# A change to a kernel

A Trainium2 kernel in raw Bass for eight cores. Each change is traced through the code before it is run; then its result is given, and at the end why.

## The inputs

From the reference program:

~~~python
D_MODEL = 1024
BATCH = 8
SEQ = 2048
DEPTH = 1
DEC_BATCH = 128
DEC_SEQ = 8
PAST_LEN = 16384
MIX_WIDTH = D_MODEL
RET_HEADS = 4
RET_DK = (MIX_WIDTH // 2) // RET_HEADS
RET_DV = RET_DK
RET_W = RET_HEADS * RET_DK
HG_HEADS = 4
HG_DK = (MIX_WIDTH - RET_W) // HG_HEADS
HG_DV = HG_DK
HG_W = HG_HEADS * HG_DK
IN_COLS = 4 * RET_W + 4 * HG_W
D_FF = 4 * D_MODEL
CHUNK = 64
ROPE_BASE = 10000.0
NORM_EPS = 1e-6
def setup_inputs(seed: int = 0) -> dict:
    key = jax.random.key(seed)
    ks = jax.random.split(key, 16)
    f32 = jnp.float32
    nrm = lambda k, shape, s: jax.random.normal(k, shape, f32) * s
    return {
        "x_prompt": nrm(ks[0], (BATCH, SEQ, D_MODEL), 1.0),
        "x_sample": nrm(ks[1], (DEC_BATCH, DEC_SEQ, D_MODEL), 1.0),
        "state_ret": nrm(ks[2], (DEPTH, DEC_BATCH, RET_HEADS, RET_DK, RET_DV), 0.3),
        "state_hgrn": nrm(ks[3], (DEPTH, DEC_BATCH, HG_HEADS, HG_DK, HG_DV), 0.3),
        "norm_mix_w": 1.0 + nrm(ks[4], (DEPTH, D_MODEL), 0.02),
        "w_in": nrm(ks[5], (DEPTH, D_MODEL, IN_COLS), D_MODEL ** -0.5),
        "ret_norm_w": 1.0 + nrm(ks[6], (DEPTH, RET_DV), 0.02),
        "hgrn_norm_w": 1.0 + nrm(ks[7], (DEPTH, HG_DV), 0.02),
        "lb_logits": nrm(ks[8], (DEPTH + 1, HG_W), 0.5),
        "w_out": nrm(ks[9], (DEPTH, MIX_WIDTH, D_MODEL), MIX_WIDTH ** -0.5),
        "norm_ffn_w": 1.0 + nrm(ks[10], (DEPTH, D_MODEL), 0.02),
        "w_up": nrm(ks[11], (DEPTH, D_MODEL, D_FF), D_MODEL ** -0.5),
        "w_down": nrm(ks[12], (DEPTH, D_FF, D_MODEL), D_FF ** -0.5),
        "final_norm_w": 1.0 + nrm(ks[13], (D_MODEL,), 0.02),
    }
~~~

## The kernel

This version passes the check below. Parts that the changes do not touch are left out, as marked.

~~~python
import numpy as np
import ml_dtypes
from contextlib import ExitStack
import concourse.bass as bass
import concourse.mybir as mybir
from concourse.bass_utils import run_bass_kernel_spmd
F32 = mybir.dt.float32
BF16 = mybir.dt.bfloat16
AF = mybir.ActivationFunctionType
ALU = mybir.AluOpType
AX = mybir.AxisListType
NCORES = 8
NT = 17
D = 1024
DFF = 4096
EPS = 1e-6
SCALE = 128.0 ** -0.5
GAM = [1.0 - 2.0 ** (-5.0 - h) for h in range(4)]
ROW = 2048
GAP = 64
SBUF_BASE = 16640
SBUF_END = 229344
CB_ORDER = (5, 4, 3, 7, 0, 1, 2, 6)
LOAD_ORDER = (5, 4, 0, 1, 2, 6, 3, 7)
CAST_ACT = (5, 7, 9, 11, 13)
BLOCKS = [[0, 1, 2], [3, 4, 5], [6, 7, 8], [9, 10, 11], [12, 13, 14], [15, 16]]
NB = len(BLOCKS)
NPIECE = 16 * NB
NR = 6
SAMPLE = (1, 2, 3, 4)
class Places:
    def __init__(self, nc, at):
        self.nc = nc
        self.at = at
    def __call__(self, name, shape, dtype):
        n = 4 if dtype == F32 else 2
        for s in shape:
            n *= s
        t = self.nc.alloc_sbuf_tensor_at(name, [128] + list(shape), dtype, offset=self.at)
        self.at += (n + 63) // 64 * 64
        assert self.at <= SBUF_END, (name, self.at)
        return t[tuple(slice(None) for _ in range(len(shape) + 1))]
def bc_mid(ap2, n):
    return ap2.unsqueeze(1).broadcast_to([128, n, ap2.shape[1]])
def bc_last(ap2, n):
    return ap2.unsqueeze(2).broadcast_to([128, ap2.shape[1], n])
def heads(ap2):
    return ap2.rearrange("p (h d) -> p h d", h=4)
def build_nc():
    nc = bass.Bass("TRN2", target_bir_lowering=False)
    def din(name, shape, dt=F32):
        return nc.dram_tensor(name, list(shape), dt, kind="ExternalInput").ap()
    def dout(name, shape, dt=F32):
        return nc.dram_tensor(name, list(shape), dt, kind="ExternalOutput").ap()
# ... lines 55 to 76 left out
    wu_s = nc.dram_tensor("wu_s", [8, 128, 8, 512], BF16, kind="Internal").ap()
    wd_s = nc.dram_tensor("wd_s", [8, 128, 4, 1024], BF16, kind="Internal").ap()
    wo_s = nc.dram_tensor("wo_s", [128, 8, 1024], BF16, kind="Internal").ap()
    with ExitStack() as ctx:
        A = Places(nc, SBUF_BASE)
# ... lines 82 to 154 left out
        def q_of(j, h):
            return qtT[0][:, h, :] if j == 16 else qtP[j // 2 % 2][:, h, j % 2, :]
        def k_of(j, h):
            return ktT[:, h, :] if j == 16 else ktP[j // 2 % 2][:, h, j % 2, :]
        def half_heads(bufs, i):
            return bufs[i // 2 % 2][:, 2 * (i % 2):2 * (i % 2) + 2, :, :].rearrange("p h i t -> p (h i t)")
        A2 = Places(nc, at_ogT)
        S0f = [A2(f"S0f{k}", [8, 128], F32) for k in range(3)]
# ... lines 163 to 182 left out
        ps = [ctx.enter_context(nc.psum_tensor(f"ps{k}", [128, 512], F32))[:, :] for k in range(8)]
        def PS4(k):
            return heads(ps[k])
        def PST(k):
            return ps[k].bitcast(BF16).rearrange("p (k t) -> p k t", k=8)
        RING = (0, 1, 2)
        T0, T1, RA, RU, RO = 3, 4, 5, 6, 7
        def sem(name):
            return ctx.enter_context(nc.semaphore(name))
# ... lines 192 to 225 left out
        a_e2 = sem("a_e2")
        v_qtT = sem("v_qtT")
        v_ktT = sem("v_ktT")
        g_qrot = sem("g_qrot")
        g_ktm = sem("g_ktm")
# ... lines 231 to 309 left out
        NCST = 3
        FREE = {5: a_tanh, 4: a_silq, 3: a_gate, 7: a_gateh, 0: v_rotq, 1: v_rotk, 2: v_vp, 6: a_vph}
        ORDER = [(cb, i) for cb in LOAD_ORDER for i in range(2)]
        STEP = {}
# ... lines 314 to 324 left out
        EARLY = 6
        OP_BANKS = [[RING[(len(ORDER) + 2 * l + half) % 3] for half in range(2)] for l in range(3)]
        def up_bank(b, f):
            return (f + 2) % 6 if b in SAMPLE else f % 8
        def tr_bank(b, l):
            return (3, 5, 7)[l] if b == 0 else 7
        NEXT = ({0: (("out", 0),), 2: (("tr", 0), ("out", 1)), 4: (("tr", 1), ("out", 2)), 6: (("tr", 2),)},
                {1: (("out", 0),), 2: (("out", 1),), 3: (("tr", 0), ("out", 2)), 4: (("tr", 1),), 6: (("tr", 2),)})
        AFTER = ((1, 2, 3), (2, 3, 3))
        LATE = ((0, 0, 0), (0, 1, 1))
        block = ctx.enter_context(nc.Block())
        @block.sync
        def _(sp):
            def load_consts(pairs, done):
                for dst, src in pairs:
                    sp.dma_start(out=dst, in_=src).then_inc(done, 16)
            def load_x_mixer(i):
                if i >= 2:
                    sp.wait_ge(v_h, i - 1)
                sp.dma_start(out=xt[i % 2], in_=x[i]).then_inc(d_x[i % 2], 16)
            def load_win(n):
                if n >= 4:
                    done = [k for k in range(n - 3) if (k in CAST_ACT) == (n - 4 in CAST_ACT)]
                    sp.wait_ge(a_win if n - 4 in CAST_ACT else v_win, len(done))
                sp.dma_start(out=wf[n % 4], in_=w_in[LOAD_ORDER[n // 2], :, 4 * (n % 2):4 * (n % 2) + 4, :]).then_inc(d_wf[n % 4], 16)
            def load_cs(p):
                if p >= 2:
                    sp.wait_ge(v_rotk, 2 * p - 2)
                sp.dma_start(out=cs[p % 2], in_=cs_d[p]).then_inc(d_cs[p % 2], 16)
# ... lines 354 to 381 left out
            def load_state(u):
                h, half = u // 2 % 4, u % 2
                src = (sret, shg)[u // 8]
                if u >= 4:
                    sp.wait_ge(d_s1[u % 4], 16 * (u // 4))
                elif u == 3:
                    sp.wait_ge(d_st, 32)
                else:
                    sp.wait_ge(p_pm, 2 * u + 2)
                sp.dma_start(out=S0f[u % 4], in_=src[h, half]).then_inc(d_s0[u % 4], 16)
            def store_state(u):
                h, half = u // 2 % 4, u % 2
                dst = (srs, shs)[u // 8]
                if u < 8:
                    sp.wait_ge(a_s1, u + 1)
                else:
                    sp.wait_ge(v_s1, u - 7)
                sp.dma_start(out=dst[h, half], in_=S0f[u % 4]).then_inc(d_s1[u % 4], 16)
            def uses(b, l):
                return sum(len(BLOCKS[k]) > l for k in range(b % 2, b + 1, 2))
            def load_x(b, l):
                if l < len(BLOCKS[b]):
                    if b >= 2:
                        sp.wait_ge(d_y[b % 2][l], 16 * uses(b - 2, l))
                    sp.dma_start(out=Xb[b % 2][:, l, :], in_=x[BLOCKS[b][l]]).then_inc(d_xb[b % 2][l], 16)
            def store_y(b, l):
                if l < len(BLOCKS[b]):
                    sp.wait_ge(v_y, first[b] + l + 1)
                    sp.dma_start(out=y[BLOCKS[b][l]], in_=Xb[b % 2][:, l, :]).then_inc(d_y[b % 2][l], 16)
# ... lines 411 to 427 left out
            for n in range(NPIECE):
# ... lines 429 to 432 left out
                elif n == 5:
                    sp.wait_ge(p_hT, NT)
                    sp.wait_ge(v_ktT, NT)
                elif n == 8:
                    sp.wait_ge(d_std, 16 * 8)
# ... lines 438 to 474 left out
        def _(g):
# ... lines 476 to 487 left out
            def stage(n):
                if n < 8:
                    g.dma_start(out=wu_s[n].rearrange("p (a k) n -> p a (k n)", a=2), in_=w_up[n, :, :, 0:ROW]).then_inc(d_stu, 16)
                elif n == 8:
                    g.dma_start(out=wo_s.rearrange("p (a k) n -> p a (k n)", a=4), in_=w_out[:, :, 0:ROW]).then_inc(d_sto, 16)
                elif n < 17:
                    g.dma_start(out=wd_s[n - 9].rearrange("p (a f) n -> p a (f n)", a=2), in_=w_down[n - 9, :, :, 0:ROW]).then_inc(d_std, 16)
            def rotated(i, first, second, dst):
                rv = rt[first], rt[second]
                x_cos = rv[0].rearrange("p (h two) d -> p h two d", two=2)
                x_sin = rv[1].rearrange("p (h two) d -> p h two d", two=2)
                dv = dst.rearrange("p h (two d) -> p h two d", two=2)
                g.tensor_tensor(out=dv[:, :, 0, :], in0=x_cos[:, :, 0, :], in1=x_sin[:, :, 1, :], op=ALU.subtract)
                return g.tensor_tensor(out=dv[:, :, 1, :], in0=x_sin[:, :, 0, :], in1=x_cos[:, :, 1, :], op=ALU.add)
            def decayed_cs(i):
                if i == 0:
                    g.wait_ge(d_gt, 16)
                g.wait_ge(d_cs[i // 2 % 2], 16 * (i // 4 + 1))
                if i >= 1:
                    g.wait_ge(v_rotq, i)
                tab = cs[i // 2 % 2][:, :, i % 2, :].unsqueeze(2).broadcast_to([128, 2, 4, 64])
                pw = gtab[:, 0 if i < 16 else 1, 2, :].unsqueeze(1).unsqueeze(3).broadcast_to([128, 2, 4, 64])
                g.tensor_tensor(out=qtab, in0=tab, in1=pw, op=ALU.mult).then_inc(g_qtab, 1)
            def rotated_q(i):
                g.wait_ge(v_rotq, i + 1)
                if i >= 2:
                    g.wait_ge(p_qk, i - 1)
                rotated(i, 0, 1, qrot[i % 2]).then_inc(g_qrot, 1)
            def rotated_k(i):
                g.wait_ge(v_rotk, i + 1)
                if i >= 2:
                    g.wait_ge(p_ur, i - 1)
                rotated(i, 2, 3, ktm[i % 2]).then_inc(g_ktm, 1)
            def decayed_ret(j):
                g.wait_ge(v_Sr, j + 1)
                g.tensor_tensor(out=Sr, in0=Sr, in1=bc_last(gtab[:, 0, 1, :], 128), op=ALU.mult).then_inc(g_Sr, 1)
            def decayed_hg(j, c):
                g.wait_ge(v_Sh, 2 * j + c + 1)
                last = lastP[j // 2 % 2][:, :, j % 2, c:c + 1]
                g.tensor_tensor(out=Sh, in0=Sh, in1=last.broadcast_to([128, 4, 128]), op=ALU.mult).then_inc(g_Sh, 1)
            def normed_ret(j):
                g.wait_ge(v_t1r, j + 1)
                g.wait_ge(a_rr, j + 1)
                g.tensor_tensor(out=ogT[:, j, 0:4, :], in0=heads(t1r), in1=heads(rsr),
                                op=ALU.mult).then_inc(g_ogr, 1)
            def normed_hg(j):
                g.wait_ge(v_t1h, j + 1)
                g.wait_ge(a_rh, j + 1)
                g.tensor_tensor(out=ogT[:, j, 4:8, :], in0=heads(t1h), in1=heads(rsh),
                                op=ALU.mult).then_inc(g_ogh, 1)
# ... lines 538 to 562 left out
            def normed_sample(s):
                h = 2 * (s % 2)
                g.wait_ge(v_t1s, s + 1)
                g.wait_ge(a_rs, s + 1)
                g.tensor_tensor(out=ogT[:, NT - 1, 4 * (s // 2) + h:4 * (s // 2) + h + 2, :], in0=heads(t1r)[:, 0:2, :],
                                in1=heads(rsr)[:, 0:2, :], op=ALU.mult).then_inc(g_ogs, 1)
# ... lines 569 to 578 left out
                g.tensor_tensor(out=Vexp[u % 2][:, 4 * k:4 * k + 4, :], in0=bc_last(rowm[:, s0:s0 + 4], 128),
                                in1=bc_mid(src[:, h, :], 4), op=ALU.mult).then_inc(g_vx, 1)
            for b in range(NB):
                n = 128 * len(BLOCKS[b])
                if b in SAMPLE:
                    u0 = 4 * SAMPLE.index(b)
                    expanded(u0, 0)
                    expanded(u0, 1)
                for f in range(1, 32, 2):
                    m = 32 * b + f
                    g.wait_ge(a_rl, m + 1)
                    if b >= 1:
                        if f < 28:
                            g.wait_ge(p_q, 7 * (b - 1) + f // 4 + 1)
                        else:
                            g.wait_ge(p_dn, first[b])
                    g.tensor_tensor(out=aT[:, f, 0:n], in0=rl[m % 4][:, 0:n], in1=rl[m % 4][:, 0:n],
                                    op=ALU.mult).then_inc(g_aT, 1)
                    if b in SAMPLE and f < 24 and f % 4 == 3:
                        expanded(u0 + f // 8 + 1, f // 4 % 2)
                if b in SAMPLE:
                    normed_sample(SAMPLE.index(b))
        @block.tensor
        def _(pe):
            def proj(cb, i):
                bank = bank_of[i, cb]
                n = CB_ORDER.index(cb)
                if i == 0:
                    m = 2 * LOAD_ORDER.index(cb) + 2
                    acts = len([k for k in CAST_ACT if k < m])
                    pe.wait_ge(v_win, m - acts)
                    if acts:
                        pe.wait_ge(a_win, acts)
                if cb == 5:
                    pe.wait_ge(a_hT, min(i // 2 * 2 + 2, NT))
                if (cb, i) in last_use:
                    cb0, i0 = last_use[cb, i]
                    pe.wait_ge(FREE[cb0], i0 + 1)
                if cb in (3, 4, 5, 7) and i < 16:
                    for k in range(2):
                        h = 2 * (i % 2) + k
                        for kc in range(8):
                            mm = pe.matmul(ps[bank][:, 256 * k:256 * k + 256].rearrange("p (i t) -> p i t", i=2),
                                           lhsT=win[n][:, kc, h * 128:(h + 1) * 128], rhs=hT[:, i // 2 * 2:i // 2 * 2 + 2, kc, :],
                                           start=kc == 0, stop=kc == 7)
                elif cb in (3, 4, 5, 7):
                    for h in range(4):
                        for kc in range(8):
                            mm = pe.matmul(PS4(bank)[:, h, :], lhsT=win[n][:, kc, h * 128:(h + 1) * 128], rhs=hT[:, i, kc, :],
                                           start=kc == 0, stop=kc == 7)
                else:
                    for kc in range(8):
                        mm = pe.matmul(ps[bank], lhsT=hT[:, i, kc, :], rhs=win[n][:, kc, :],
                                       start=kc == 0, stop=kc == 7)
                mm.then_inc(p_cb[cb], 1)
            def h_transposes(i):
                pe.wait_ge(v_h, i + 1)
                if i >= 1:
                    pe.wait_ge(a_hT, i)
                if i >= 4:
                    pe.wait_ge(v_qkT, i - 3)
                for kc in range(8):
                    mm = pe.transpose(out=PST(T0)[:, kc, :], in_=hbf[i % 2][:, kc * 128:(kc + 1) * 128], identity=ident)
                mm.then_inc(p_hT, 1)
            def qk_transposes(j):
                pe.wait_ge(g_qrot, j + 1)
                pe.wait_ge(g_ktm, j + 1)
                pe.wait_ge(a_hT, min(j + 4, NT))
                for h in range(4):
                    pe.transpose(out=PST(T0)[:, h, :], in_=qrot[j % 2][:, h, :], identity=ident)
                for h in range(4):
                    mm = pe.transpose(out=PST(T0)[:, 4 + h, :], in_=ktm[j % 2][:, h, :], identity=ident)
                mm.then_inc(p_qk, 1)
            def kt_transposes(j):
                pe.wait_ge(v_ktT, j + 1)
                if j >= 1:
                    pe.wait_ge(a_lh, j)
                for h in range(4):
                    mm = pe.transpose(out=PST(T1)[:, h, :], in_=k_of(j, h), identity=ident)
                mm.then_inc(p_kt, 1)
            def scores_ret(j):
                pe.wait_ge(v_qkT, j + 1)
                if j >= 1:
                    pe.wait_ge(v_ATh, j)
                for h in range(4):
                    mm = pe.matmul(PS4(RA)[:, h, :], lhsT=qkT[:, 4 + h, :], rhs=qkT[:, h, :], start=True, stop=True)
                mm.then_inc(p_Ar, 1)
            def scores_hg(j):
                pe.wait_ge(v_qtT, j + 1)
                pe.wait_ge(v_ktT, j + 1)
                pe.wait_ge(v_ATm, j + 1)
                for h in range(4):
                    mm = pe.matmul(PS4(RA)[:, h, :], lhsT=k_of(j, h), rhs=q_of(j, h), start=True, stop=True)
                mm.then_inc(p_Ah, 1)
            def update_ret(j):
                pe.wait_ge(v_vp, j + 1)
                if j >= 1:
                    pe.wait_ge(v_Sh, 2 * j)
                for h in range(4):
                    mm = pe.matmul(PS4(RU)[:, h, :], lhsT=ktm[j % 2][:, h, :], rhs=vp[j % 2][:, h, :], start=True, stop=True)
                mm.then_inc(p_ur, 1)
            def out_ret(j):
                pe.wait_ge(v_ATm, j + 1)
                if j >= 1:
                    pe.wait_ge(a_Sbr, j)
                    pe.wait_ge(v_t1h, j)
                for h in range(4):
                    pe.matmul(PS4(RO)[:, h, :], lhsT=vp[j % 2][:, h, :], rhs=ATm[:, h, :], start=True, stop=False)
                    mm = pe.matmul(PS4(RO)[:, h, :], lhsT=Sbr[:, h, :], rhs=qkT[:, h, :], start=False, stop=True)
                mm.then_inc(p_or, 1)
            def update_hg(j, c):
                if c == 0:
                    pe.wait_ge(v_ktmh, 2 * j + 1)
                    pe.wait_ge(a_vph, j + 1)
                    pe.wait_ge(v_Sr, j + 1)
                else:
                    pe.wait_ge(v_ktmh, 2 * j + 2)
                    pe.wait_ge(v_Sh, 2 * j + 1)
                for h in range(4):
                    mm = pe.matmul(PS4(RU)[:, h, :], lhsT=ktz[c][:, h, :], rhs=vph[j % 2][:, h, :], start=True, stop=True)
                mm.then_inc((p_u1, p_u2)[c], 1)
            def out_hg(j):
                pe.wait_ge(v_ATh, j + 1)
                pe.wait_ge(v_t1r, j + 1)
                pe.wait_ge(a_Sbh, 2 * j + 1)
                for h in range(4):
                    pe.matmul(PS4(RO)[:, h, :], lhsT=vph[j % 2][:, h, :], rhs=ATh[:, h, :], start=True, stop=False)
                    pe.matmul(PS4(RO)[:, h, 0:64], lhsT=Sbh[1][:, h, :], rhs=q_of(j, h)[:, 0:64], start=False, stop=False)
                    mm = pe.matmul(PS4(RO)[:, h, 64:128], lhsT=Sbh[0][:, h, :], rhs=q_of(j, h)[:, 64:128], start=False, stop=True)
                mm.then_inc(p_oh, 1)
            def sums_ret(j):
                pe.wait_ge(a_sqr, j + 1)
                pe.wait_ge(v_ktmh, 2 * j + 2)
                pe.matmul(ps[T1], lhsT=ones, rhs=sqr, start=True, stop=True).then_inc(p_ssr, 1)
            def sums_hg(j):
                pe.wait_ge(a_sqh, j + 1)
                pe.wait_ge(a_lr, j + 1)
                pe.matmul(ps[T1], lhsT=ones, rhs=sqh, start=True, stop=True).then_inc(p_ssh, 1)
            pe.wait_ge(d_c0, 16 * 3)
            pe.wait_ge(g_init, 6)
            h_transposes(0)
            h_transposes(1)
            for cb, i in ORDER[0:16]:
                proj(cb, i)
                if (cb, i) == (6, 1):
                    h_transposes(2)
                elif (cb, i) == (3, 1):
                    h_transposes(3)
            for s in range(2, 17):
                j = s - 2
                units = STEP[s]
                proj(*units[0])
                qk_transposes(j)
                proj(*units[1])
                kt_transposes(j)
                scores_ret(j)
                proj(*units[2])
                scores_hg(j)
                update_ret(j)
                proj(*units[3])
                out_ret(j)
                update_hg(j, 0)
                proj(*units[4])
# ... lines 742 to 752 left out
            def up_freed(m):
                pe.wait_ge(a_rl, m + 1)
# ... lines 755 to 791 left out
            def h2_transposes(b, l):
# ... lines 793 to 802 left out
                if b >= 1:
                    pe.wait_ge(v_x1, min(first[b] + AFTER[b - 1 in SAMPLE][l], first[b + 1]))
                for kc in range(8):
                    mm = pe.transpose(out=PST(tr_bank(b, l))[:, kc, :], in_=h2[t % 2][:, kc * 128:(kc + 1) * 128], identity=ident)
                mm.then_inc(p_h2T, 1)
            def sample_out(u):
# ... lines 809 to 813 left out
                O = PS4(6)[:, h, :]
# ... lines 815 to 822 left out
            def sample_update(u, k):
                h = u // 2 % 4
                pe.wait_ge(g_vx, 2 * u + k + 1)
                if u % 4 or k:
                    pe.wait_ge(v_us, 2 * u + k)
                pe.matmul(ps[7], lhsT=(ktm[0] if u < 8 else ktmh)[:, h, :], rhs=Vexp[u % 2][:, 4 * k:4 * k + 4, :],
                          start=True, stop=True).then_inc(p_us, 1)
            def sample_sums(s):
                pe.wait_ge(v_us, 8 * s + 8)
                pe.wait_ge(a_sqs, s + 1)
                sq = (sqr if s < 2 else sqh)[:, 0:256]
                pe.matmul(ps[7][:, 0:256], lhsT=ones, rhs=sq, start=True, stop=True).then_inc(p_sss, 1)
# ... lines 835 to 973 left out
        def _(v):
# ... lines 975 to 980 left out
            def normed(i):
                v.wait_ge(a_ss1, i + 1)
                if i >= 2:
                    v.wait_ge(p_hT, i - 1)
                v.tensor_scalar(out=hbf[i % 2], in0=xt[i % 2], scalar1=ss1[:, i % 2, :], scalar2=None,
                                op0=ALU.mult).then_inc(v_h, 1)
            def cast_win(n):
                v.wait_ge(d_wf[n % 4], 16 * (n // 4 + 1))
                for k in range(4):
                    kc = 4 * (n % 2) + k
                    op = v.tensor_scalar(out=win[CB_ORDER.index(LOAD_ORDER[n // 2])][:, kc, :], in0=wf[n % 4][:, k, :],
                                         scalar1=nmixT[:, kc:kc + 1], scalar2=None, op0=ALU.mult)
                op.then_inc(v_win, 1)
            def copy_qkT(j):
                v.wait_ge(p_qk, j + 1)
                if j >= 1:
                    v.wait_ge(p_or, j)
                v.tensor_copy(out=qkT, in_=PST(T0)).then_inc(v_qkT, 1)
            def copy_ktz(j, c):
                v.wait_ge(p_kt, j + 1)
                if j >= 1:
                    v.wait_ge((p_u1, p_u2)[c], j)
                r = slice(64 * c, 64 * c + 64)
                v.tensor_copy(out=ktz[c][r], in_=PST(T1)[r, 0:4, :]).then_inc(v_ktmh, 1)
            def copy_ktmh():
                v.wait_ge(p_kt, NT)
                v.wait_ge(p_u1, 16)
                v.tensor_copy(out=ktmh, in_=PST(T1)[:, 0:4, :]).then_inc(v_ktmh, 1)
            def mask_ret(j):
                v.wait_ge(p_Ar, j + 1)
                mk = 0 if j < 16 else 2
                v.tensor_tensor(out=ATm, in0=PS4(RA), in1=bc_mid(masks[:, mk, :], 4), op=ALU.mult).then_inc(v_ATm, 1)
            def mask_hg(j):
                v.wait_ge(p_Ah, j + 1)
                if j >= 1:
                    v.wait_ge(p_oh, j)
                mk = 1 if j < 16 else 3
                v.tensor_tensor(out=ATh, in0=PS4(RA), in1=bc_mid(masks[:, mk, :], 4), op=ALU.mult).then_inc(v_ATh, 1)
            def state_ret(j):
                v.wait_ge(p_ur, j + 1)
                if j >= 1:
                    v.wait_ge(g_Sr, j)
                    v.wait_ge(a_Sbr, j)
                v.tensor_tensor(out=Sr, in0=Sr, in1=PS4(RU), op=ALU.add).then_inc(v_Sr, 1)
            def state_hg(j, c):
                n = 2 * j + c
                v.wait_ge((p_u1, p_u2)[c], j + 1)
                if n >= 1:
                    v.wait_ge(g_Sh, n)
                    v.wait_ge(a_Sbh, n)
                v.tensor_tensor(out=Sh, in0=Sh, in1=PS4(RU), op=ALU.subtract).then_inc(v_Sh, 1)
            def gated_ret(j):
                v.wait_ge(a_sqr, j + 1)
                v.wait_ge(a_gate, j // 2 * 2 + 2)
                if j >= 1:
                    v.wait_ge(g_ogr, j)
                v.scalar_tensor_tensor(out=heads(t1r), in0=PS4(RO), scalar=nwT[:, 0:1], in1=gateP[j // 2 % 2][:, :, j % 2, :],
                                       op0=ALU.mult, op1=ALU.mult).then_inc(v_t1r, 1)
            def gated_hg(j):
                v.wait_ge(a_sqh, j + 1)
                v.wait_ge(a_gateh, j // 2 * 2 + 2)
                if j >= 1:
                    v.wait_ge(g_ogh, j)
                v.scalar_tensor_tensor(out=heads(t1h), in0=PS4(RO), scalar=nwT[:, 1:2], in1=gatehP[j // 2 % 2][:, :, j % 2, :],
                                       op0=ALU.mult, op1=ALU.mult).then_inc(v_t1h, 1)
            def rotary(i, cb):
                bank = bank_of[i, cb]
                r0 = 0 if cb == 0 else 2
                v.wait_ge(p_cb[cb], i + 1)
                if i >= 1:
                    v.wait_ge(g_qrot if cb == 0 else g_ktm, i)
                if cb == 0:
                    v.wait_ge(g_qtab, i + 1)
                    pv = ps[bank].rearrange("p (h two d) -> p h two d", h=4, two=2)
                    for k in range(2):
                        op = v.tensor_tensor(out=rt[k].rearrange("p (h two) d -> p h two d", two=2), in0=pv,
                                             in1=qtab[:, k].unsqueeze(2).broadcast_to([128, 4, 2, 64]), op=ALU.mult)
                    op.then_inc(v_rotq, 1)
                    return
                v.wait_ge(d_cs[i // 2 % 2], 16 * (i // 4 + 1))
                tab = cs[i // 2 % 2]
                pv = ps[bank].rearrange("p (h d) -> p h d", h=8)
                v.tensor_tensor(out=rt[r0], in0=pv, in1=bc_mid(tab[:, 0, i % 2, :], 8), op=ALU.mult)
                v.tensor_tensor(out=rt[r0 + 1], in0=pv, in1=bc_mid(tab[:, 1, i % 2, :], 8),
                                op=ALU.mult).then_inc(v_rotk, 1)
            def decay(i):
                v.wait_ge(a_tanh, i + 1)
                b1 = B1[i % 2]
                for k in range(4 if i == 16 else 2):
                    h = k if i == 16 else 2 * (i % 2) + k
                    c = slice(128 * k, 128 * k + 128) if i == 16 else slice(256 * k, 256 * k + 256)
                    op = v.tensor_scalar(out=b1[:, c], in0=b1[:, c], scalar1=homl[:, h:h + 1],
                                         scalar2=lbh[:, h:h + 1], op0=ALU.mult, op1=ALU.add)
                op.then_inc(v_f, 1)
            def scan(i):
                v.wait_ge(a_ln, i + 1)
                if i >= 2:
                    v.wait_ge(v_ktT, i - 1)
                    v.wait_ge(a_e2, i - 1)
                v.tensor_tensor_scan(out=B3[i % 2], data0=scanm[:, 0 if i < 16 else 1, :], data1=B2[i % 2], initial=0.0,
                                     op0=ALU.mult, op1=ALU.add).then_inc(v_scan, 1)
            def kt_qt(i):
                v.wait_ge(a_e2, i + 1)
                if i < 16 and i >= 4:
                    v.wait_ge(p_Ah, i // 2 * 2 - 2)
                v.scalar_tensor_tensor(out=ktT.rearrange("p h t -> p (h t)") if i == 16 else half_heads(ktP, i), in0=B1[i % 2],
                                       scalar=-1.0, in1=B3[i % 2], op0=ALU.add, op1=ALU.mult).then_inc(v_ktT, 1)
                v.wait_ge(a_silq, i + 1)
                if i < 16 and i >= 4:
                    v.wait_ge(p_oh, i // 2 * 2 - 2)
                v.scalar_tensor_tensor(out=qtT[0].rearrange("p h t -> p (h t)") if i == 16 else half_heads(qtP, i), in0=B4[i % 2],
                                       scalar=SCALE, in1=B2[i % 2], op0=ALU.mult, op1=ALU.mult).then_inc(v_qtT, 1)
            def values_ret(i):
                v.wait_ge(p_cb[2], i + 1)
                if i >= 2:
                    v.wait_ge(p_ur, i - 1)
                v.tensor_tensor(out=vp[i % 2], in0=PS4(bank_of[i, 2]), in1=bc_last(gtab[:, 0 if i < 16 else 1, 0, :], 128),
                                op=ALU.mult).then_inc(v_vp, 1)
            v.wait_ge(v_lb, 3)
            normed(0)
            cast_win(0)
            normed(1)
            cast_win(1)
            cast_win(2)
            decay(0)
            cast_win(3)
            decay(1)
            cast_win(4)
            cast_win(6)
            v.wait_ge(g_scanm, 3)
            scan(0)
            rotary(0, 0)
            scan(1)
            cast_win(8)
            rotary(1, 0)
            kt_qt(0)
            rotary(0, 1)
            kt_qt(1)
            cast_win(10)
            rotary(1, 1)
            normed(2)
            v.wait_ge(d_gt, 16)
            values_ret(0)
            cast_win(12)
            values_ret(1)
            normed(3)
            cast_win(14)
            cast_win(15)
            v.wait_ge(d_cst, 16 * NCST)
            v.wait_ge(g_pad, 2)
            for s in range(2, 17):
                j = s - 2
                first_half = s % 2 == 0
                copy_qkT(j)
                if first_half:
                    decay(s)
                mask_ret(j)
                copy_ktz(j, 0)
                if first_half and s < 16:
                    decay(s + 1)
                mask_hg(j)
                state_ret(j)
                copy_ktz(j, 1)
                state_hg(j, 0)
                if s == 2:
                    normed(4)
                gated_ret(j)
                scan(s)
                rotary(s, 0)
                kt_qt(s)
                rotary(s, 1)
                state_hg(j, 1)
                values_ret(s)
                gated_hg(j)
                if s + 3 < NT:
                    normed(s + 3)
            def gated_sample(s):
                h = 2 * (s % 2)
                v.wait_ge(a_sqs, s + 1)
                v.wait_ge(p_us, 8 * s + 8)
                v.wait_ge(a_gate if s < 2 else a_gateh, NT)
                v.scalar_tensor_tensor(out=t1r[:, 0:256], in0=ps[6][:, 128 * h:128 * h + 256],
                                       scalar=nwT[:, s // 2:s // 2 + 1], in1=(gate if s < 2 else gateh)[0][:, 128 * h:128 * h + 256],
                                       op0=ALU.mult, op1=ALU.mult).then_inc(v_t1s, 1)
            def sample_states(u, k):
                h, half = u // 2 % 4, u % 2
                v.wait_ge(d_s0[u % 4], 16 * (u // 4 + 1))
                v.wait_ge(a_s0b, u + 1)
                v.wait_ge(p_us, 2 * u + k + 1)
                st = S0f[u % 4][:, 4 * k:4 * k + 4, :]
                v.tensor_tensor(out=st, in0=st, in1=PS4(7), op=ALU.add if u < 8 else ALU.subtract).then_inc(v_us, 1)
                if u >= 8 and k == 1:
                    v.wait_ge(v_us, 2 * u + 2)
                    evec = heads(B2[0])[:, h, :].rearrange("p (j e) -> p j e", e=8)[:, 8 * half:8 * half + 8, 7]
                    v.tensor_tensor(out=S0f[u % 4], in0=S0f[u % 4], in1=bc_last(evec, 128), op=ALU.mult).then_inc(v_s1, 1)
            def residual(b, l):
                t = first[b] + l
                xb = Xb[b % 2][:, l, :]
                if b >= 1:
                    v.wait_ge(p_pm, t + 1)
                v.wait_ge(d_xb[b % 2][l], 16 * sum(len(BLOCKS[k]) > l for k in range(b % 2, b + 1, 2)))
                for half in range(2):
                    xh = xb[:, half * 512:(half + 1) * 512]
                    if b == 0 and half == 0:
                        v.wait_ge(p_ph, l + 1)
                    if half == 1:
                        v.wait_ge(p_pm, t + 1)
                    op = v.tensor_tensor(out=xh, in0=xh, in1=ps[OP_BANKS[l][half] if b == 0 else 6 + half], op=ALU.add)
                    if b == 0 and half == 0:
                        op.then_inc(v_xh, 1)
                op.then_inc(v_x1, 1)
            def normed_residual(b, l):
                t = first[b] + l
                v.wait_ge(a_ss2, t + 1)
                if t >= 2:
                    v.wait_ge(p_h2T, t - 1)
                v.scalar_tensor_tensor(out=h2[t % 2], in0=Xb[b % 2][:, l, :], scalar=ss2[:, t % 2, :], in1=nffn,
                                       op0=ALU.mult, op1=ALU.mult).then_inc(v_h2, 1)
            def squared_relu(b, f):
                m = 32 * b + f
                n = 128 * len(BLOCKS[b])
                v.wait_ge(a_rl, m + 1)
                if b >= 1:
                    if f < 28:
                        v.wait_ge(p_q, 7 * (b - 1) + f // 4 + 1)
                    else:
                        v.wait_ge(p_dn, first[b])
                v.tensor_tensor(out=aT[:, f, 0:n], in0=rl[m % 4][:, 0:n], in1=rl[m % 4][:, 0:n],
                                op=ALU.mult).then_inc(v_aT, 1)
            def result(b, l):
                t = first[b] + l
                xb = Xb[b % 2][:, l, :]
                v.wait_ge(p_dn, t + 1)
                for half in range(2):
                    xh = xb[:, half * 512:(half + 1) * 512]
                    op = v.tensor_tensor(out=xh, in0=xh, in1=ps[2 * l + half], op=ALU.add)
                op.then_inc(v_x2, 1)
            def normed_result(b, l):
                t = first[b] + l
                xb = Xb[b % 2][:, l, :]
                v.wait_ge(a_ss3, t + 1)
                v.scalar_tensor_tensor(out=xb, in0=xb, scalar=ss3[:, t % 2, :], in1=nfin,
                                       op0=ALU.mult, op1=ALU.mult).then_inc(v_y, 1)
            def normed_result_half(b, l, half):
                t = first[b] + l
                xh = Xb[b % 2][:, l, 512 * half:512 * half + 512]
                if half == 0:
                    v.wait_ge(a_ss3, t + 1)
                op = v.scalar_tensor_tensor(out=xh, in0=xh, scalar=ss3[:, t % 2, :], in1=nfin[:, 512 * half:512 * half + 512],
                                            op0=ALU.mult, op1=ALU.mult)
                if half == 1:
                    op.then_inc(v_y, 1)
# ... lines 1233 to 1302 left out
        def _(a):
            cnt = [0]
            def rstd(ss, n, done):
                cnt[0] += 1
                a.activation(out=ss, in_=ss, func=AF.Ln, scale=1.0 / n, bias=epst[:, 0:1]).then_inc(a_c, 1)
                a.wait_ge(a_c, cnt[0])
                a.activation(out=ss, in_=ss, func=AF.Exp, scale=-0.5).then_inc(done, 1)
            def square_x(i):
                a.wait_ge(d_x[i % 2], 16 * (i // 2 + 1))
                if i >= 2:
                    a.wait_ge(p_hT, i - 1)
                    a.wait_ge(v_h, i - 1)
                cnt[0] += 1
                a.activation(out=hbf[i % 2], in_=xt[i % 2], func=AF.Square, accum_out=ss1[:, i % 2, :]).then_inc(a_c, 1)
                a.wait_ge(a_c, cnt[0])
                rstd(ss1[:, i % 2, :], D, a_ss1)
            def copy_hT(i):
                a.wait_ge(p_hT, i + 1)
                a.activation(out=hT[:, i, :, :], in_=PST(T0), func=AF.Copy).then_inc(a_hT, 1)
            def cast_win(n):
                a.wait_ge(d_wf[n % 4], 16 * (n // 4 + 1))
                for k in range(4):
                    kc = 4 * (n % 2) + k
                    op = a.activation(out=win[CB_ORDER.index(LOAD_ORDER[n // 2])][:, kc, :], in_=wf[n % 4][:, k, :], func=AF.Copy,
                                      scale=nmixT[:, kc:kc + 1])
                op.then_inc(a_win, 1)
            def tanh_f(i):
                a.wait_ge(p_cb[5], i + 1)
                if i >= 2:
                    a.wait_ge(v_ktT, i - 1)
                a.activation(out=B1[i % 2], in_=ps[bank_of[i, 5]], func=AF.Tanh, scale=0.5).then_inc(a_tanh, 1)
            def silu_q(i):
                a.wait_ge(p_cb[4], i + 1)
                if i >= 2:
                    a.wait_ge(v_qtT, i - 1)
                a.activation(out=B4[i % 2], in_=ps[bank_of[i, 4]], func=AF.Silu).then_inc(a_silq, 1)
            def silu_g(i):
                a.wait_ge(p_cb[3], i + 1)
                if i < 16 and i >= 4:
                    a.wait_ge(v_t1r, i // 2 * 2 - 2)
                a.activation(out=gate[0] if i == 16 else half_heads(gateP, i), in_=ps[bank_of[i, 3]], func=AF.Silu).then_inc(a_gate, 1)
            def silu_gh(i):
                a.wait_ge(p_cb[7], i + 1)
                if i < 16 and i >= 4:
                    a.wait_ge(v_t1h, i // 2 * 2 - 2)
                a.activation(out=gateh[0] if i == 16 else half_heads(gatehP, i), in_=ps[bank_of[i, 7]], func=AF.Silu).then_inc(a_gateh, 1)
            def log_f(i):
                a.wait_ge(v_f, i + 1)
                if i >= 2:
                    a.wait_ge(v_qtT, i - 1)
                a.activation(out=B2[i % 2], in_=B1[i % 2], func=AF.Ln).then_inc(a_ln, 1)
            def exp_f(i):
                a.wait_ge(v_scan, i + 1)
                if i < 16:
                    if i >= 4:
                        a.wait_ge(g_Sh, 4 * (i // 2) - 4)
                    ends = B3[i % 2].rearrange("p (h i c t) -> p h i c t", h=2, i=2, c=2)[:, :, :, :, 63]
                    a.activation(out=lastP[i // 2 % 2][:, 2 * (i % 2):2 * (i % 2) + 2, :, :], in_=ends, func=AF.Exp)
                a.activation(out=B2[i % 2], in_=B3[i % 2], func=AF.Exp).then_inc(a_e1, 1)
                a.wait_ge(a_e1, i + 1)
                a.activation(out=B3[i % 2], in_=B3[i % 2], func=AF.Exp, scale=-1.0).then_inc(a_e2, 1)
            def copy_vph(i):
                a.wait_ge(p_cb[6], i + 1)
                if i >= 2:
                    a.wait_ge(p_oh, i - 1)
                    a.wait_ge(p_u2, i - 1)
                a.activation(out=vph[i % 2], in_=PS4(bank_of[i, 6]), func=AF.Copy).then_inc(a_vph, 1)
            def square_ret(j):
                a.wait_ge(p_or if j < 16 else p_os, j + 1 if j < 16 else 8)
                if j >= 1:
                    a.wait_ge(p_ssr, j)
                a.activation(out=sqr, in_=ps[RO if j < 16 else 6], func=AF.Square).then_inc(a_sqr, 1)
            def square_hg(j):
                a.wait_ge(p_oh if j < 16 else p_os, j + 1 if j < 16 else 16)
                if j >= 1:
                    a.wait_ge(p_ssh, j)
                a.activation(out=sqh, in_=ps[RO if j < 16 else 6], func=AF.Square).then_inc(a_sqh, 1)
            def rstd_ret(j):
                a.wait_ge(p_ssr, j + 1)
                if j >= 1:
                    a.wait_ge(g_ogr, j)
                a.activation(out=rsr, in_=ps[T1 if j < 16 else 7], func=AF.Ln, scale=1.0 / 128, bias=epst[:, 0:1]).then_inc(a_lr, 1)
                a.wait_ge(a_lr, j + 1)
                a.activation(out=rsr, in_=rsr, func=AF.Exp, scale=-0.5).then_inc(a_rr, 1)
            def rstd_hg(j):
                a.wait_ge(p_ssh, j + 1)
                if j >= 1:
                    a.wait_ge(g_ogh, j)
                a.activation(out=rsh, in_=ps[T1 if j < 16 else 7], func=AF.Ln, scale=1.0 / 128, bias=epst[:, 0:1]).then_inc(a_lh, 1)
                a.wait_ge(a_lh, j + 1)
                a.activation(out=rsh, in_=rsh, func=AF.Exp, scale=-0.5).then_inc(a_rh, 1)
            def cast_ret(j):
                a.wait_ge(g_Sr, j + 1)
                a.wait_ge(p_or, j + 1)
                a.activation(out=Sbr, in_=Sr, func=AF.Copy).then_inc(a_Sbr, 1)
            def cast_hg(j, c):
                a.wait_ge(g_Sh, 2 * j + c + 1)
                if c == 1:
                    a.wait_ge(p_oh, j + 1)
                elif j >= 1:
                    a.wait_ge(p_oh, j)
                a.activation(out=Sbh[c], in_=Sh, func=AF.Copy).then_inc(a_Sbh, 1)
            a.wait_ge(v_lb, 1)
            a.preload_act_table_set("silu_and_others")
            a.activation(out=lb, in_=lb, func=AF.Tanh, scale=0.5).then_inc(a_lb, 1)
            a.wait_ge(g_init, 6)
            a.wait_ge(v_lb, 3)
            a.preload_act_table_set("natural_log_exp_and_others")
            square_x(0)
            square_x(1)
            copy_hT(0)
            copy_hT(1)
            a.preload_act_table_set("silu_and_others")
            tanh_f(0)
            tanh_f(1)
            cast_win(5)
            silu_q(0)
            silu_q(1)
            a.preload_act_table_set("natural_log_exp_and_others")
            log_f(0)
            log_f(1)
            cast_win(7)
            exp_f(0)
            cast_win(9)
            exp_f(1)
            square_x(2)
            cast_win(11)
            square_x(3)
            copy_vph(0)
            copy_vph(1)
            cast_win(13)
            copy_hT(2)
            a.preload_act_table_set("silu_and_others")
            silu_g(0)
            silu_g(1)
            copy_hT(3)
            silu_gh(0)
            silu_gh(1)
            for s in range(2, 17):
                j = s - 2
                if s > 2:
                    copy_vph(s - 1)
                    a.preload_act_table_set("silu_and_others")
                if s == 16:
                    tanh_f(16)
                    cast_hg(j - 1, 1)
                    silu_q(16)
                    silu_g(16)
                    silu_gh(16)
                else:
                    one, other = (tanh_f, silu_q) if s % 2 == 0 else (silu_g, silu_gh)
                    i = s // 2 * 2
                    one(i)
                    if j >= 1:
                        cast_hg(j - 1, 1)
                    one(i + 1)
                    other(i)
                    other(i + 1)
                a.preload_act_table_set("natural_log_exp_and_others")
                if s == 2:
                    square_x(4)
                square_ret(j)
                cast_ret(j)
                log_f(s)
                cast_hg(j, 0)
                if 2 < s < NT - 2:
                    copy_hT(s + 2)
                exp_f(s)
                square_hg(j)
                rstd_ret(j)
                if s == 2:
                    copy_hT(4)
                if s + 3 < NT:
                    square_x(s + 3)
                rstd_hg(j)
            copy_vph(16)
            cast_hg(14, 1)
            def sample_cast(u):
                a.wait_ge(d_s0[u % 4], 16 * (u // 4 + 1))
                if u >= 2:
                    a.wait_ge(p_os, u - 1)
                else:
                    a.wait_ge(g_ogr, 16)
                    a.wait_ge(g_ogh, 16)
                if u >= 4 and u % 4 == 0:
                    a.wait_ge(g_ogs, u // 4)
                a.activation(out=S0b[u % 2], in_=S0f[u % 4], func=AF.Copy).then_inc(a_s0b, 1)
            def square_sample(s):
                h = 2 * (s % 2)
                a.wait_ge(p_os, 4 * s + 4)
                a.activation(out=(sqr if s < 2 else sqh)[:, 0:256], in_=ps[6][:, 128 * h:128 * h + 256], func=AF.Square).then_inc(a_sqs, 1)
            def rstd_sample(s):
                a.wait_ge(p_sss, s + 1)
                a.activation(out=rsr[:, 0:256], in_=ps[7][:, 0:256], func=AF.Ln, scale=1.0 / 128.0, bias=epst).then_inc(a_ls, 1)
                a.wait_ge(a_ls, s + 1)
                a.activation(out=rsr[:, 0:256], in_=rsr[:, 0:256], func=AF.Exp, scale=-0.5).then_inc(a_rs, 1)
            def sample_decay(u):
                a.wait_ge(v_us, 2 * u + 2)
                a.activation(out=S0f[u % 4], in_=S0f[u % 4], func=AF.Copy, scale=GAM[u // 2] ** 8).then_inc(a_s1, 1)
            def norm2(b, l):
                t = first[b] + l
                a.wait_ge(v_x1, t + 1)
                if t >= 2:
                    a.wait_ge(p_h2T, t - 1)
                    a.wait_ge(v_h2, t - 1)
                cnt[0] += 1
                a.activation(out=h2[t % 2], in_=Xb[b % 2][:, l, :], func=AF.Square, accum_out=ss2[:, t % 2, :]).then_inc(a_c, 1)
                a.wait_ge(a_c, cnt[0])
                rstd(ss2[:, t % 2, :], D, a_ss2)
            def copy_h2T(b, l):
                t = first[b] + l
                a.wait_ge(p_h2T, t + 1)
                if b >= 1:
                    a.wait_ge(p_up, 32 * b)
                a.activation(out=h2T[:, :, l * 128:(l + 1) * 128], in_=PST(tr_bank(b, l)), func=AF.Copy).then_inc(a_h2T, 1)
            def relu(b, f):
                m = 32 * b + f
                n = 128 * len(BLOCKS[b])
                a.wait_ge(p_up, m + 1)
                if m >= 4:
                    a.wait_ge(g_aT if f % 2 else v_aT, (m - 4) // 2 + 1)
                a.activation(out=rl[m % 4][:, 0:n], in_=ps[up_bank(b, f)][:, 0:n], func=AF.Relu).then_inc(a_rl, 1)
            def norm3(b, l):
                t = first[b] + l
                a.wait_ge(v_x2, t + 1)
                if t >= 2:
                    a.wait_ge(v_y, t - 1)
                cnt[0] += 1
                a.activation(out=sq3, in_=Xb[b % 2][:, l, :], func=AF.Square, accum_out=ss3[:, t % 2, :]).then_inc(a_c, 1)
                a.wait_ge(a_c, cnt[0])
                rstd(ss3[:, t % 2, :], D, a_ss3)
            norm2(0, 0)
            square_ret(15)
            norm2(0, 1)
            cast_hg(15, 0)
            copy_h2T(0, 0)
            rstd_ret(15)
            square_hg(15)
            copy_h2T(0, 1)
            rstd_hg(15)
            norm2(0, 2)
            copy_h2T(0, 2)
            for b in range(NB):
                if b in SAMPLE:
                    s = SAMPLE.index(b)
                    sample_cast(4 * s)
                for f in range(32):
                    relu(b, f)
                    if b in SAMPLE:
                        if f in (1, 9, 17):
                            norm3(b - 1, f // 8)
                    elif b >= 1 and f in (1, 5, 9) and f // 4 < len(BLOCKS[b - 1]):
                        norm3(b - 1, f // 4)
                    if b in SAMPLE:
                        u = 4 * s + f // 8
                        if f % 8 == 4 and u < 4 * s + 3:
                            sample_cast(u + 1)
                        if s < 2 and f % 8 == 2 and f >= 8:
                            sample_decay(u - 1)
                        if f == 28:
                            square_sample(s)
                if b in SAMPLE:
                    if s < 2:
                        sample_decay(4 * s + 3)
                    rstd_sample(s)
                if b + 1 < NB:
                    if b in SAMPLE:
                        norm2(b + 1, 0)
                        for l in range(1, len(BLOCKS[b + 1])):
                            norm2(b + 1, l)
                            copy_h2T(b + 1, l - 1)
                        copy_h2T(b + 1, len(BLOCKS[b + 1]) - 1)
                    else:
                        for l in range(len(BLOCKS[b + 1])):
                            norm2(b + 1, l)
                            copy_h2T(b + 1, l)
            norm3(NB - 1, 0)
            xl = Xb[(NB - 1) % 2][:, 1, :]
            a.wait_ge(v_xl, 1)
            a.activation(out=sq3[:, 0:512], in_=xl[:, 0:512], func=AF.Square, accum_out=ssl[:, 0:1]).then_inc(a_sl, 1)
            a.wait_ge(v_x2, NT)
            a.activation(out=sq3[:, 512:1024], in_=xl[:, 512:1024], func=AF.Square, accum_out=ssl[:, 1:2]).then_inc(a_sl, 1)
            a.wait_ge(a_sl, 2)
            a.wait_ge(v_sl, 1)
            a.activation(out=ssl[:, 1:2], in_=ssl[:, 1:2], func=AF.Ln, scale=1.0 / D, bias=ssl[:, 0:1]).then_inc(a_sl, 1)
            a.wait_ge(a_sl, 3)
            a.activation(out=ssl[:, 1:2], in_=ssl[:, 1:2], func=AF.Exp, scale=-0.5).then_inc(a_sl, 1)
            a.wait_ge(a_sl, 4)
            a.wait_ge(v_yl, 1)
            a.activation(out=xl[:, 0:512], in_=yl[:, 0:512], func=AF.Copy, scale=ssl[:, 1:2]).then_inc(a_yh, 1)
    return nc
def _consts():
    f32 = np.float32
    half = 64
    inv_freq = (f32(10000.0) ** (-(np.arange(half, dtype=f32)) / f32(half))).astype(f32)
    pos = np.zeros((128, NT), dtype=f32)
    for i in range(16):
        pos[:, i] = i * 128 + np.arange(128)
    pos[:, 16] = 16384 + (np.arange(128) % 8)
    ang = (pos[:, :, None] * inv_freq[None, None, :]).astype(f32)
    cs = np.stack([np.cos(ang).astype(f32), np.sin(ang).astype(f32)], axis=1)
    gam = np.array(GAM, dtype=np.float64)
    lg = np.log(gam)
    gtab = np.zeros((128, 2, 3, 4), dtype=f32)
    p = np.arange(128)
    for kind, j in ((0, p), (1, p % 8)):
        gtab[:, kind, 0, :] = np.exp(-(j[:, None] + 1) * lg[None, :]) * SCALE
        gtab[:, kind, 2, :] = np.exp((j[:, None] + 1) * lg[None, :])
    gtab[:, 0, 1, :] = np.exp(128 * lg)[None, :]
    gtab[:, 1, 1, :] = np.exp(8 * lg)[None, :]
# ... lines 1613 to 1622 left out
    bf = ml_dtypes.bfloat16
    return {
        "ident": np.eye(128, dtype=f32).astype(bf),
        "cs": np.ascontiguousarray(np.pad(cs, ((0, 0), (0, 0), (0, 1), (0, 0))).reshape(128, 2, 9, 2, 64).transpose(2, 0, 1, 3, 4)),
# ... lines 1627 to 1630 left out
_NC_CACHE = {}
def kernel(x_prompt, x_sample, state_ret, state_hgrn, norm_mix_w, w_in, ret_norm_w, hgrn_norm_w,
# ... lines 1633 to 1672 left out
    hg_s = np.concatenate([joined(r["shs"]) for r in rs], axis=0)[None]
    return (y_prompt.astype(f32), y_sample.astype(f32), ret_p.astype(f32), hg_p.astype(f32),
            ret_s.astype(f32), hg_s.astype(f32))
~~~

## The check

Each version is built for the chip and then run in the instruction-level simulator with its race detector on. The run must end, and the outputs must be finite and agree with the reference within bounds. A version can fail by a data race, a semaphore race, a deadlock, NaN or inf, wrong values, a read of memory that it has not written, or a refusal by the build. The simulator fills memory that was never written with NaN and refuses most reads of bytes that still belong to an earlier tile.

## Change 1, to the kernel above

~~~diff
--- before.py
+++ after.py
@@ -1145,12 +1145,12 @@
                 if s == 2:
                     normed(4)
                 gated_ret(j)
+                rotary(s, 0)
                 scan(s)
-                rotary(s, 0)
-                kt_qt(s)
                 rotary(s, 1)
                 state_hg(j, 1)
                 values_ret(s)
+                kt_qt(s)
                 gated_hg(j)
                 if s + 3 < NT:
                     normed(s + 3)
@@ -1377,11 +1377,12 @@
                 if j >= 1:
                     a.wait_ge(p_ssh, j)
                 a.activation(out=sqh, in_=ps[RO if j < 16 else 6], func=AF.Square).then_inc(a_sqh, 1)
-            def rstd_ret(j):
+            def log_ret(j):
                 a.wait_ge(p_ssr, j + 1)
                 if j >= 1:
                     a.wait_ge(g_ogr, j)
                 a.activation(out=rsr, in_=ps[T1 if j < 16 else 7], func=AF.Ln, scale=1.0 / 128, bias=epst[:, 0:1]).then_inc(a_lr, 1)
+            def root_ret(j):
                 a.wait_ge(a_lr, j + 1)
                 a.activation(out=rsr, in_=rsr, func=AF.Exp, scale=-0.5).then_inc(a_rr, 1)
             def rstd_hg(j):
@@ -1468,8 +1469,9 @@
                 if 2 < s < NT - 2:
                     copy_hT(s + 2)
                 exp_f(s)
+                log_ret(j)
                 square_hg(j)
-                rstd_ret(j)
+                root_ret(j)
                 if s == 2:
                     copy_hT(4)
                 if s + 3 < NT:
@@ -1536,7 +1538,8 @@
             norm2(0, 1)
             cast_hg(15, 0)
             copy_h2T(0, 0)
-            rstd_ret(15)
+            log_ret(15)
+            root_ret(15)
             square_hg(15)
             copy_h2T(0, 1)
             rstd_hg(15)
~~~

### Trace

1. Hunks in order.
 - VectorE, steps s = 2..16: `rotary(s, 0)` moves ahead of `scan(s)`. `kt_qt(s)` moves from between the two rotaries to after `values_ret(s)`. Touched: ktP/qtP/ktT, B1–B4, rt, vp, Sh; v_ktT, v_qtT, v_scan, v_rotq, v_rotk, v_vp, v_Sh.
 - ScalarE: `rstd_ret` is split into `log_ret` and `root_ret` (rsr, bank T1, a_lr, a_rr).
 - ScalarE loop: `log_ret(j)` comes before `square_hg(j)`, `root_ret(j)` after it.
 - ScalarE tail: `log_ret(15)` and `root_ret(15)` are called back to back.

2. The split. `log_ret(j)` waits `p_ssr, j + 1`, and `sums_ret` waits `a_sqr, j + 1` and `v_ktmh, 2 * j + 2`; neither comes from `square_hg`. Could PE need a_sqh before `sums_ret(j)`? The printed bodies of `out_hg` and `update_hg` do not wait on it, and `sums_hg`, which does, also waits `a_lr, j + 1`. The PE order around them is left out, but no cycle shows. `root_ret` keeps its wait `a_lr, j + 1`, so its in-place read of rsr follows the Ln. Tail order is unchanged.

3. Early `rotary(s, 0)`: it waits `p_cb[0], s + 1`, `g_qtab, s + 1`, `g_qrot, s`. Does any of these need `scan(s)`? In the printed lines scan feeds only `exp_f(s)` through v_scan. At s = 4, `rotated_q(3)` and `decayed_cs(4)` rest on v_rotq 4, posted in step 3. The unit order of STEP is left out; the printed lines show no cycle.

4. Late `kt_qt(s)`, first for inputs. It reads B1, B3, B4, B2 after `a_e2, s + 1` and `a_silq, s + 1`. B1 is overwritten by `tanh_f(s+2)`, which waits `v_ktT, i - 1` = s+1. B4 is covered by `silu_q`'s v_qtT wait, B2 by `log_f`'s. B3 is covered by `scan(s+2)`, which waits `v_ktT, s + 1`. Inputs are held.

5. `state_hg(j, 1)` now precedes `kt_qt(s)`. It needs p_u2, and `update_hg(j, 1)` waits `v_ktmh, 2 * j + 2` and `v_Sh, 2 * j + 1`, both posted earlier in the step. No need for `kt_qt(s)` there.

6. Readers of its output. For i < 16, `half_heads(ktP, i)` selects `bufs[i // 2 % 2][:, 2 * (i % 2):2 * (i % 2) + 2, :, :]`: an even i writes heads 0–1 for both tiles of the pair, an odd i heads 2–3. Reader `k_of(j, h)` takes all four heads of tile j. So tile 2 needs kt_qt(2) and kt_qt(3).

7. `kt_transposes(j)` waits `v_ktT, j + 1`. At j = 2 that is 3, met by kt_qt(0), kt_qt(1), kt_qt(2); kt_qt(3) raises it to 4. So the wait does not cover heads 2–3. Which other wait orders kt_qt(3), issued in VectorE step 3, before the transposes in PE step s = 4?

8. Other waits before it in PE step 4: `qk_transposes(2)` has g_qrot 3, g_ktm 3, a_hT 6. The first two follow rotaries of tile 2; `copy_hT(5)` on ScalarE precedes `exp_f(3)`. `kt_transposes(2)` itself waits `a_lh, 2`, reached by `rstd_hg(1)`, after exp_f(3) in ScalarE order: that supplies kt_qt(3)'s input, not its completion. `rstd_hg(1)` waits p_ssh and g_ogh 1, and g_ogh 1 rests on gated_hg(0) of step 2.

9. `proj(*units[0])` and `proj(*units[1])` wait on FREE of a bank's earlier user. With three RING banks those users are most likely late units of step 3: v_rotk 4, v_vp 4 or a_vph. Before the change v_rotk 4 and v_vp 4 both came after kt_qt(3) on the in-order VectorE queue. Now rotary(3, 1) and values_ret(3) both precede kt_qt(3), so neither count covers it. Only a_tanh or a_silq of tile 5 would, through `tanh_f(5)` waiting v_ktT 4; ScalarE takes those in step 4, and STEP and last_use are left out.

10. The next VectorE operations after kt_qt(3) are gated_hg(1), then copy_qkT(2). PE meets v_qkT 3 in `scores_ret(2)` and v_t1h 2 in `out_ret(2)`, both after `kt_transposes(2)`. Thus PE may read ktP[1] heads 2–3 while kt_qt(3) is still to write them. It recurs at even j = 4, 6, …, 14. At j = 0 both halves are written in the prologue, ahead of rotary(1, 1). For odd j the wait itself counts both halves.

11. `scores_hg(2)` reads the same buffers and q_of, but waits `v_ATm, 3`: mask_ret(2) is issued after kt_qt(3) and the scores are safe. Tile 16 has its own ktT and waits v_ktT 17.

12. Forecast: the split of rstd looks sound; the moved kt_qt most likely removes the only ordering for heads 2–3 of even tiles. A RAW race between VectorE's write of ktP and TensorE's transposes is expected first, at j = 2, before any wrong value is compared. The remaining doubt is the unseen STEP order.

Verdict before the run: it fails with a data race (chance of passing: 10 in 100).

### Result

The version failed with a data race.

~~~text
RaceCondition: Single-core race (core 0)
READ(ktP1_119) without proper synchronization with prior op WRITE(ktP1_119) which is DVE instruction #111, but this READ is only synchronized with DVE instructions through #110.
Prior Instruction I-8805 : DVE TensorScalarPtr out=[dt.bfloat16@ktP1_119_set+512:[[1024, 128], [1, 512]]] in=[dt.float32@B1_1_95_set:[[512, 128], [1, 512]], -1, dt.float32@B3_1_101_set:[[512, 128], [1, 512]]] op0=AluOpType.add reverse0=False op1=AluOpType.mult reverse1=False apply_transpose=False is_tensor_scalar_addr=False is_scalar_tensor_tensor=True is_tensor_tensor_scan=False negate_second_output=False  update:S[v_ktT]++1
Current Instruction I-2062 :  PE Matmult out=[dt.bfloat16@ps4_set+256:[[1024, 128], [1, 128]]] in=[dt.bfloat16@ident_44_set:[[128, 128], [1, 128]], dt.bfloat16@ktP1_119_set+512:[[1024, 128], [1, 128]]] start_tensor_calc=True stop_tensor_calc=True is_transpose=True tile_size=(128, 128) tile_position=(0, 0) 
~~~

## Trying a fix

Step 7 found this, with the order in step 10: DVE #111 is `kt_qt(3)`'s write of heads 2–3 (`ktP1`, +512), and `kt_transposes(2)`, covered only through #110, reads head 2 there. Its wait must count both halves of a pair; `scores_hg` is covered by `v_ATm`.

~~~diff
--- before.py
+++ after.py
@@ -651,5 +651,5 @@
                 mm.then_inc(p_qk, 1)
             def kt_transposes(j):
-                pe.wait_ge(v_ktT, j + 1)
+                pe.wait_ge(v_ktT, min(j // 2 * 2 + 2, NT))
                 if j >= 1:
                     pe.wait_ge(a_lh, j)
~~~

Even j below 16 now waits for count j + 2, posted by `kt_qt(j + 1)`; odd j keeps j + 1, and tile 16 is capped at 17. That producer sits in VectorE step j + 1, while the transposes sit in PE step j + 2, and its `p_Ah` and `p_oh` waits name older tiles, so no cycle shows. The remaining risk is a left-out reader near tile 16 that relied on the earlier place of `kt_qt`. Chance of passing: 86 in 100.

The patched version passed the check.

The run confirms that waiting for both halves of a pair cures the race and that the moved `kt_qt` and the split `rstd_ret` pass the check; the patched version was not run on a chip. TensorE gives up starting the transposes of an even tile before `kt_qt(j + 1)`, which is order that the data needs. `scores_hg` keeps counts of `j + 1` and rests on `v_ATm`; the same count could be written there.

## Why change 1 failed

A reader must be ordered after every write that fills what it takes, here by its own count or by another wait ahead of it; for an even tile below 16, `half_heads` spreads that over two calls of `kt_qt`. Before change 1, `kt_qt(s)` stood ahead of `rotary(s, 1)` and `values_ret(s)`, so a bank wait on their counts probably covered it; STEP is left out. On a chip PE could transpose heads 2–3 before they are written: the Trainium skill says that engines synchronize only through semaphores. That harm is not run.

The trace in hindsight. The forecast was right, by the real cause. Steps 6 to 10 decided it. Two steps are inexact, though neither changes the forecast. Step 10 leaves out `normed(6)`, which VectorE issues between `gated_hg(1)` and `copy_qkT(2)`; no printed wait of PE step 4 ahead of `kt_transposes(2)` asks for its v_h 7. Step 9's "only" is too narrow: `silu_q(4)` follows `tanh_f(5)` on the in-order ScalarE queue, so a_silq of tile 4 would have covered the write as well. Step 9 rested on the left-out STEP and last_use for which units PE waits on; the result settles that no such wait covered the write. Step 2's doubt about the left-out PE order is settled as to the check: the patched version, which keeps the rstd split, passed.

To carry over. When a producer that writes half of a pair per call is moved later on its queue, check that each reader's own wait counts both halves or that another wait ahead of it covers them, as `v_ATm` does for `scores_hg`; a count of j + 1 may have held only because later work on that queue was waited for.
